# Pacing of the DMA-accumulated convolution taps and of weight splitting around the index-query projection

A Trainium2 kernel in Tile, reviewed for correctness before it was run.

## The reference

~~~python
import jax, jax.numpy as jnp
from jax import lax
import numpy as np
D_MODEL = 1024
BATCH = 1
SEQ = 256
DEPTH = 1
N_MEM = 256
CONV_CH = D_MODEL
CONV_WIDTH = 31
N_HEADS = 8
HEAD_DIM = D_MODEL // N_HEADS
ATTN_W = N_HEADS * HEAD_DIM
IDX_HEADS = 8
IDX_DIM = 64
TOPK_MAX = 256
Q_BLOCK = 128
X_HEADS = 4
X_HEAD_DIM = 128
X_W = X_HEADS * X_HEAD_DIM
D_FF = 4 * D_MODEL
EPS = 1e-6
IN_SIZES = (CONV_CH, CONV_CH, ATTN_W, ATTN_W, ATTN_W, IDX_HEADS * IDX_DIM, IDX_DIM, IDX_HEADS, D_MODEL, D_MODEL)
IN_WIDTH = sum(IN_SIZES)
kernel_name = "hybrid_conformer_dsa_gated_block"
def _rmsnorm(x, g):
    x32 = x.astype(jnp.float32)
    y = x32 * lax.rsqrt(jnp.mean(x32 * x32, axis=-1, keepdims=True) + EPS)
    return y.astype(x.dtype) * g
def _layernorm(x, g, b):
    x32 = x.astype(jnp.float32)
    mu = jnp.mean(x32, axis=-1, keepdims=True)
    xc = x32 - mu
    var = jnp.mean(xc * xc, axis=-1, keepdims=True)
    return (xc * lax.rsqrt(var + EPS)).astype(x.dtype) * g + b
def _split_cols(z, sizes):
    offs = []
    acc = 0
    for s in sizes[:-1]:
        acc += s
        offs.append(acc)
    return jnp.split(z, offs, axis=-1)
def _conformer_conv(a, gate, conv_w, conv_b, ln_g, ln_b, w_out):
    u = a * jax.nn.sigmoid(gate)
    u = lax.conv_general_dilated(
        u, conv_w[:, None, :].astype(u.dtype), window_strides=(1,),
        padding=[(CONV_WIDTH - 1, 0)], dimension_numbers=('NWC', 'WIO', 'NWC'),
        feature_group_count=CONV_CH) + conv_b
    u = jax.nn.silu(_layernorm(u, ln_g, ln_b))
    return u @ w_out
def _dsa_attention(q, k, v, qi, ki, wi):
    B, L = q.shape[0], q.shape[1]
    k_top = min(TOPK_MAX, L // 4)
    nb = L // Q_BLOCK
    key_pos = jnp.arange(L)
    ki32 = ki.astype(jnp.float32)
    def to_blocks(a):
        return a.reshape((B, nb, Q_BLOCK) + a.shape[2:]).swapaxes(0, 1)
    def block(args):
        qb, qib, wb, bi = args
        q_pos = bi * Q_BLOCK + jnp.arange(Q_BLOCK)
        causal = key_pos[None, :] <= q_pos[:, None]
        logits = jnp.einsum('bqhd,bsd->bqhs', qib.astype(jnp.float32), ki32) * (IDX_DIM ** -0.5)
        score = jnp.einsum('bqh,bqhs->bqs', wb.astype(jnp.float32), jax.nn.relu(logits))
        score = jnp.where(causal[None], score, -jnp.inf)
        _, idx = lax.top_k(score, k_top)
        valid = idx <= q_pos[None, :, None]
        k_sel = jax.vmap(lambda kb, ib: kb[ib])(k, idx)
        v_sel = jax.vmap(lambda vb, ib: vb[ib])(v, idx)
        s = jnp.einsum('bqhd,bqkhd->bhqk', qb.astype(jnp.float32), k_sel.astype(jnp.float32)) * (HEAD_DIM ** -0.5)
        s = jnp.where(valid[:, None], s, -jnp.inf)
        p = jax.nn.softmax(s, axis=-1)
        return jnp.einsum('bhqk,bqkhd->bqhd', p.astype(v.dtype), v_sel)
    out = lax.map(block, (to_blocks(q), to_blocks(qi), to_blocks(wi), jnp.arange(nb)))
    return out.swapaxes(0, 1).reshape(B, L, ATTN_W)
def _cross_attention(hn, memn, wq, wkv, wo):
    B, L, _ = hn.shape
    q = (hn @ wq).reshape(B, L, X_HEADS, X_HEAD_DIM)
    kv = memn @ wkv
    k, v = jnp.split(kv, 2, axis=-1)
    k = k.reshape(B, N_MEM, X_HEADS, X_HEAD_DIM)
    v = v.reshape(B, N_MEM, X_HEADS, X_HEAD_DIM)
    s = jnp.einsum('bshd,bmhd->bhsm', q.astype(jnp.float32), k.astype(jnp.float32)) * (X_HEAD_DIM ** -0.5)
    p = jax.nn.softmax(s, axis=-1)
    o = jnp.einsum('bhsm,bmhd->bshd', p.astype(v.dtype), v).reshape(B, L, X_W)
    return o @ wo
def setup_inputs(seed: int = 0) -> dict:
    key = jax.random.key(seed)
    ks = jax.random.split(key, 24)
    f32 = jnp.float32
    def w(k, shape, fan_in):
        return jax.random.normal(k, shape, f32) * (fan_in ** -0.5)
    def gain(k, shape):
        return 1.0 + 0.02 * jax.random.normal(k, shape, f32)
    def bias(k, shape):
        return 0.02 * jax.random.normal(k, shape, f32)
    return {
        "x": jax.random.normal(ks[0], (BATCH, SEQ, D_MODEL), f32),
        "mem": jax.random.normal(ks[1], (BATCH, N_MEM, D_MODEL), f32),
        "norm_mix_g": gain(ks[2], (DEPTH, D_MODEL)),
        "w_in": w(ks[3], (DEPTH, D_MODEL, IN_WIDTH), D_MODEL),
        "b_gate": bias(ks[4], (DEPTH, 2 * D_MODEL)),
        "conv_w": w(ks[5], (DEPTH, CONV_WIDTH, CONV_CH), CONV_WIDTH),
        "conv_b": bias(ks[6], (DEPTH, CONV_CH)),
        "conv_ln_g": gain(ks[7], (DEPTH, CONV_CH)),
        "conv_ln_b": bias(ks[8], (DEPTH, CONV_CH)),
        "w_conv_out": w(ks[9], (DEPTH, CONV_CH, D_MODEL), CONV_CH),
        "w_attn_out": w(ks[10], (DEPTH, ATTN_W, D_MODEL), ATTN_W),
        "w_mix_out": w(ks[11], (DEPTH, D_MODEL, D_MODEL), D_MODEL),
        "norm_x_g": gain(ks[12], (DEPTH, D_MODEL)),
        "norm_mem_g": gain(ks[13], (DEPTH, D_MODEL)),
        "wx_q": w(ks[14], (DEPTH, D_MODEL, X_W), D_MODEL),
        "wx_kv": w(ks[15], (DEPTH, D_MODEL, 2 * X_W), D_MODEL),
        "wx_o": w(ks[16], (DEPTH, X_W, D_MODEL), X_W),
        "norm_ffn_g": gain(ks[17], (DEPTH, D_MODEL)),
        "w_ff1": w(ks[18], (DEPTH, D_MODEL, D_FF), D_MODEL),
        "w_ff2": w(ks[19], (DEPTH, D_FF, D_MODEL), D_FF),
        "norm_final_g": gain(ks[20], (D_MODEL,)),
    }
def reference(x, mem, norm_mix_g, w_in, b_gate, conv_w, conv_b, conv_ln_g, conv_ln_b,
              w_conv_out, w_attn_out, w_mix_out, norm_x_g, norm_mem_g, wx_q, wx_kv, wx_o,
              norm_ffn_g, w_ff1, w_ff2, norm_final_g):
    B, L, _ = x.shape
    h = x
    for l in range(DEPTH):
        n = _rmsnorm(h, norm_mix_g[l])
        z = n @ w_in[l]
        c_a, c_g, q, k, v, qi, ki, wi, gc_logit, ga_logit = _split_cols(z, IN_SIZES)
        bg_conv, bg_attn = jnp.split(b_gate[l], 2)
        g_conv = jax.nn.sigmoid(gc_logit + bg_conv)
        g_attn = jax.nn.sigmoid(ga_logit + bg_attn)
        y_conv = _conformer_conv(c_a, c_g, conv_w[l], conv_b[l], conv_ln_g[l], conv_ln_b[l], w_conv_out[l])
        qh = q.reshape(B, L, N_HEADS, HEAD_DIM)
        kh = k.reshape(B, L, N_HEADS, HEAD_DIM)
        vh = v.reshape(B, L, N_HEADS, HEAD_DIM)
        qih = qi.reshape(B, L, IDX_HEADS, IDX_DIM)
        wih = wi * (IDX_HEADS ** -0.5)
        y_attn = _dsa_attention(qh, kh, vh, qih, ki, wih) @ w_attn_out[l]
        h = h + (g_conv * y_conv + g_attn * y_attn) @ w_mix_out[l]
        h = h + _cross_attention(_rmsnorm(h, norm_x_g[l]), _rmsnorm(mem, norm_mem_g[l]),
                                 wx_q[l], wx_kv[l], wx_o[l])
        hf = _rmsnorm(h, norm_ffn_g[l]) @ w_ff1[l]
        h = h + jnp.square(jax.nn.relu(hf)) @ w_ff2[l]
    return _rmsnorm(h, norm_final_g)
_drawn_inputs = setup_inputs
def setup_inputs(seed=0):
    import zlib
    import numpy as np
    out = dict(_drawn_inputs(seed))
    spreads = {}
    factors = {'norm_mix_g': 3.263,
     'b_gate': 8.0,
     'conv_b': 3.866,
     'conv_ln_g': 7.228,
     'conv_ln_b': 8.0,
     'norm_x_g': 8.0,
     'norm_mem_g': 8.0,
     'norm_ffn_g': 9.772,
     'norm_final_g': 8.86}
    for name, (base, spread) in spreads.items():
        noise = np.random.default_rng([zlib.crc32(name.encode()), seed]).standard_normal(out[name].shape)
        drawn = base * np.exp(spread * noise) if base else spread * noise
        out[name] = __import__('jax').numpy.asarray(drawn.astype(out[name].dtype))
    for name, factor in factors.items():
        out[name] = (out[name] * factor).astype(out[name].dtype)
    return out
~~~

## The kernel before

This version passed the check below.

Parts that the change does not touch are left out, as marked.

~~~python
from contextlib import ExitStack
import concourse.bass as bass
import concourse.tile as tile
from concourse import mybir
from concourse.masks import make_identity
from concourse._compat import with_exitstack
F32 = mybir.dt.float32
F32R = mybir.dt.float32r
BF16 = mybir.dt.bfloat16
AF = mybir.ActivationFunctionType
ALU = mybir.AluOpType
AX = mybir.AxisListType
PSUM = bass.MemoryType.PSUM
P = 128
D = 1024
S = 256
KT = D // P
EPS = 1e-6
TAPS = 31
NH = 8
HD = 128
XH = 4
K_TOP = 64
FREE = K_TOP
IDX_SCALE = float((8 ** -0.5) * (64 ** -0.5))
ATT_SCALE = float(HD ** -0.5)
NEG_FILL = -1.0e38
NEG_TAKEN = -3.4e38
NEG_BIAS = -1.0e30
STREAM = (
# ... lines 31 to 49 left out
INDEX = {c: n for n, c in enumerate(c for c in STREAM if c[0] != "ki")}
NK = 72
N_CHUNK = KT * S
HALVES = 6
EARLY = (3,)
QUADS = 12
BY_DMA = 3
PACE = 5
WHOLE = (("conv", 0),)
SEVEN = tuple(range(1, 14))
JOINED = 14
WIDE = (0, *range(4, 13))
ADDED = (4, 6, 8, 10, 11, 12, 13)
ALL_ADDED = 13
FIRST = STREAM.index(("f1", 2))
BY_HALVES = ()
# ... lines 66 to 98 left out
def block_kernel(ctx, tc, x, xt, mem, memt, wst, wki, vecs, convw, gout, out):
# ... lines 100 to 104 left out
    cst = ctx.enter_context(tc.tile_pool(name="cst", bufs=1))
    big = ctx.enter_context(tc.tile_pool(name="big", bufs=1))
    raws = ctx.enter_context(tc.tile_pool(name="raws", bufs=3))
    highs = ctx.enter_context(tc.tile_pool(name="highs", bufs=HALVES))
    lows = ctx.enter_context(tc.tile_pool(name="lows", bufs=HALVES))
    work = ctx.enter_context(tc.tile_pool(name="work", bufs=2))
    small = ctx.enter_context(tc.tile_pool(name="small", bufs=4))
    psum = ctx.enter_context(tc.tile_pool(name="psum", bufs=2, space=PSUM))
    def t8(name, dt=F32, shape=(P, KT, S)):
        return big.tile(list(shape), dt, tag="t8", bufs=12, name=name)
    def parts_t8(name, nkt=KT):
        return Parts([t8(f"{name}{c}", F32R, (P, 4, 2, S)) for c in range(nkt // 4)])
    def w2(name, dt=F32, shape=(P, 512)):
        return work.tile(list(shape), dt, tag="w2", bufs=8, name=name)
    def w4(name, dt=F32, shape=(P, KT, P)):
        return work.tile(list(shape), dt, tag="w4", bufs=2, name=name)
    def bank(tag, bufs, name):
        return psum.tile([P, 512], F32, tag=tag, bufs=bufs, name=name)
# ... lines 123 to 147 left out
    def load(parts=1):
# ... lines 149 to 152 left out
        fetch(c, t8(f"raw{c}", F32, (P, N_CHUNK)) if c in early else raws.tile([P, N_CHUNK], F32, tag="raw", name=f"raw{c}"),
              2 if key in BY_HALVES else parts)
        if key[0] == "f2" and key[1] in ADDED:
            t = sums_of[c] = t8(f"sums{c}", F32, (P, 4, 512))
            blocks = wst[INDEX[key]].rearrange("p (j n) -> p j n", j=4)
            nc.gpsimd.dma_start(t[:, 0:2, :], blocks[:, 0:4:3, :])
            if key[1] == ALL_ADDED:
                nc.gpsimd.dma_start(t[:, 2:4, :], blocks[:, 0:4:2, :])
            nc.gpsimd.dma_start(t[:, 0:2, :], blocks[:, 1:2, :].to_broadcast([P, 2, 512]), accum_op=ALU.add)
            if key[1] == ALL_ADDED:
                nc.gpsimd.dma_start(t[:, 2:4, :], t[:, 1:2, :].to_broadcast([P, 2, 512]), accum_op=ALU.add)
                nc.gpsimd.dma_start(t[:, 3, :], blocks[:, 0, :], accum_op=ALU.add)
        if key in WHOLE:
            whole[key] = raw_of[c].rearrange("p (k n) -> p k n", k=2 * KT)
        elif c < FIRST:
            high_jobs.extend(jobs_of(c))
        elif c == FIRST:
            high_jobs.extend(last_jobs())
    def release(key, c, q, last):
        if key[0] == "f1" and key[1] > 1:
            i = 4 if key[1] == 2 else key[1] + 1
            if key[1] != 3 and i < 16:
                fetch(STREAM.index(("f1", i)), raw_of[FIRST], 2, q)
        elif last and c not in early:
            load()
    def jobs_of(c):
        key = STREAM[c]
        if key[0] == "f2" and key[1] in SEVEN:
            return seven(key, c)
        n = KT * NK if key[0] == "ki" else N_CHUNK
        parts = 1 if key[0] == "ki" else 2
        ns = [slice(q * n // parts, (q + 1) * n // parts) for q in range(parts)]
        return [Stage((*key, q), lambda q=q: high(key, c, ns[q], q, q == parts - 1), slot=key != ("f2", 15),
                      needs=(key, q)) for q in range(parts)]
    def last_jobs():
        def of(kind, i):
            return jobs_of(STREAM.index((kind, i)))
        jobs = []
        for i in range(JOINED):
            one, two = of("f1", i + 2), of("f2", i)
            half = len(two) // 2
            jobs += [one[0], *two[:half], one[1], *two[half:]] if i < JOINED - 1 else [*two[:2], one[0], two[2], one[1], two[3]]
        for i in range(JOINED, 16):
            jobs += of("f2", i)
        return jobs
    class Stage:
        def __init__(self, key, high, steps=(), slot=True, needs=None):
            self.key, self.high, self.steps, self.slot, self.needs = key, high, list(steps), slot, needs
            if not slot:
                elsewhere.add(key)
        def here(self):
            return self.needs in landed
        def step(self):
            self.steps.pop(0)()
    def seven(key, c):
        def b():
            return raw_of[c].rearrange("p (k h n) -> p k h n", k=2, h=2)
        def flat():
            return raw_of[c].rearrange("p (j n) -> p j n", j=4)
        sums = []
        def outer():
            if c in sums_of:
                sums.append(sums_of[c])
                return
            sums.append(t8(f"sums{c}", F32, (P, 4, 512)))
            dve.tensor_tensor(out=sums[0][:, 0:2, :], in0=flat()[:, 0:4:3, :],
                              in1=flat()[:, 1:2, :].to_broadcast([P, 2, 512]), op=ALU.add)
        def inner(j):
            t = sums[0]
            if key[1] != ALL_ADDED:
                dve.tensor_tensor(out=t[:, j, :], in0=t[:, j - 1, :], in1=flat()[:, 2 * j - 4, :], op=ALU.add)
            if j == 3:
                release(key, c, 1, True)
        def stage(name, src_of, n, steps=()):
            def high():
                src = src_of()
                if steps:
                    both = t8(f"{name}{c}", F32R, (P, 2, 2, 512))
                    hi, lo = both[:, 0], both[:, 1]
                else:
                    hi = highs.tile([P, N_CHUNK // 2], F32R, tag="hi", name=f"hi{c}{name}")
                    lo = lows.tile([P, N_CHUNK // 2], F32R, tag="lo", name=f"lo{c}{name}")
                    hi, lo = (w[:, : n * 512].rearrange("p (j n) -> p j n", j=n) for w in (hi, lo))
                act(hi, src, AF.Copy)
                def low():
                    dve.tensor_tensor(out=lo, in0=src, in1=hi.bitcast(F32), op=ALU.subtract)
                    prepared[(*key, name)] = (hi, lo)
                low_jobs.append(low)
            return Stage((*key, name), high, steps, not steps, (key, 0))
        return [stage("left", lambda: b()[:, :, 0, :], 2), stage("last", lambda: flat()[:, 3:4, :], 1),
                stage("outer", lambda: sums[0][:, 0:2, :], 2, (outer,)),
                stage("inner", lambda: sums[0][:, 2:4, :], 2, (lambda: inner(2), lambda: inner(3)))]
    def high(key, c, ns, q, last):
        raw, n = raw_of[c], ns.stop - ns.start
        if (*key, q) in elsewhere:
            both = t8(f"both{c}_{q}", F32R, (P, 2, n))
            hi, lo = both[:, 0, :], both[:, 1, :]
        else:
            hi = highs.tile([P, N_CHUNK // 2], F32R, tag="hi", name=f"hi{c}_{q}")[:, :n]
            lo = lows.tile([P, N_CHUNK // 2], F32R, tag="lo", name=f"lo{c}_{q}")[:, :n]
        act(hi, raw[:, ns], AF.Copy)
        def low():
            dve.tensor_tensor(out=lo, in0=raw[:, ns], in1=hi.bitcast(F32), op=ALU.subtract)
            prepared[(*key, q)] = (hi, lo)
            release(key, c, q, last)
        low_jobs.append(low)
    def split_high():
        if high_jobs and high_jobs[0].here() and (not high_jobs[0].slot or nsplit[0] - nused[0] < HALVES - held[0]):
            job = high_jobs.pop(0)
            nsplit[0] += job.slot
            while job.steps:
                job.step()
            job.high()
    def split_low():
        if low_jobs:
            low_jobs.pop(0)()
        for job in high_jobs[:3]:
            if job.steps and job.here():
                job.step()
                break
    nsplit, nused, held = [0], [0], [1]
    def weights(kind, i, half, kt):
        key = (kind, i, half)
        while key not in prepared:
            split_high()
            split_low()
        nused[0] += key not in elsewhere
        return [w if kt is None else w.rearrange("p (k n) -> p k n", k=kt) for w in prepared.pop(key)]
    chains, fours, fill, turn, done, ended = [], [], [], [0], [], []
    added = [(1, 5000)] * 5 + [(2, 5000)] * 2 + [(2, 2500), (3, 3000)] * 5 + [(3, 5000)] * 8
    shifts = [*range(20, 13, -1), *(s for s in range(13, 8, -1) for _ in range(2)), *range(8, 0, -1)]
    add_next, ready, held_back = [0.0], {}, []
    def add_some():
        if added and added[0][0] in ready and pe.total >= add_next[0]:
            pair, pause = added.pop(0)
            add_next[0] = pe.total + pause
            ready[pair]()
            if pair not in [p for p, _ in added]:
                held_back.append((pe.total + 10000, pair))
        if held_back and pe.total >= held_back[0][0]:
            fill.extend(queues.pop(held_back.pop(0)[1]))
    def split_ahead():
        split_low()
        split_high()
    def tick():
        for c in list(chains):
            if next(c, "end") == "end":
                chains.remove(c)
        while (len(fill) > 1 or (fill and (len(ended) > 5 or nused[0] < 5))) and dve.total < pe.total - (1000 if len(done) < 4 else 0):
            fill_one()
        if fours and next(fours[0], "end") == "end":
            fours.clear()
        dve.total = max(dve.total, pe.total - 2000)
        add_some()
    def fill_one():
        some = [q for q in fill[:3] if q is not turn[0]] or fill
        q = some[0] if len(some[0]) < 10 and len(fill) > 3 else max(some, key=len)
        turn[0] = q
        q.pop(0)()
        if not q:
            fill.remove(q)
    def finish(chain):
        while chain in chains:
            tick()
    def start(gen):
        chains.append(gen)
        return gen
    def split(hi, lo, src):
        act(hi, src, AF.Copy)
        dve.tensor_tensor(out=lo, in0=src, in1=hi.bitcast(F32), op=ALU.subtract)
    def mm3(ps, ah, al, bh, bl, start, stop):
        pe.matmul(ps, ah, bh, start=start, stop=False)
        pe.matmul(ps, ah, bl, start=False, stop=False)
        pe.matmul(ps, al, bh, start=False, stop=stop)
    def mm_b(ps, wh, wl, x2, kt, start, stop):
        mm3(ps, wh, wl, x2.high(kt), x2.low(kt), start, stop)
    def tile_b(ps, w, x2, kts=range(KT), wide=False, late=False, back=False):
        ps = ps[: w[0].shape[2]]
        def lows(last):
            for kt in kts:
                pe.matmul(ps[:, S:], w[1][:, kt, :], x2.high(kt), start=False, stop=last and kt == KT - 1)
        if wide and not late:
            for kt in kts:
                pe.matmul(ps, w[0][:, kt, :], x2.both(kt), start=kt == 0, stop=back and kt == KT - 1)
                if back and kt == 0:
                    lows(False)
            if not back:
                lows(True)
            return
        for kt in kts:
            wh, wl = w[0][:, kt, :], w[1][:, kt, :]
            if not wide:
                mm_b(ps[:, :S], wh, wl, x2, kt, kt == 0, kt == KT - 1)
            elif kt == 0:
                pe.matmul(ps, wh, x2.both(kt), start=True, stop=False)
                pe.matmul(ps[:, S:], wl, x2.high(kt), start=False, stop=False)
            else:
                pe.matmul(ps[:, S:], wl, x2.high(kt), start=False, stop=False)
                pe.matmul(ps, wh, x2.both(kt), start=False, stop=kt == KT - 1)
    back = [False]
    def is_wide(kind, ct):
        return kind in ("f1", "qi", "gc", "ga", "ao", "xk", "q", "k") or (kind in ("mix", "co") and ct < 6)
    def tile_behind(ps, w, x2, row, back=False):
        both = ps.rearrange("p (a n) -> p a n", a=2)
        def lows(last):
            for kt in range(KT):
                pe.matmul(both[:, 1, row:], w[1][:, kt, :], x2.high(kt)[:, row:], start=False, stop=last and kt == KT - 1)
        for kt in range(KT):
            lo = row
            pe.matmul(both[:, :, lo:], w[0][:, kt, :], x2.behind(kt, lo), start=kt == 0, stop=back and kt == KT - 1)
            if back and kt == 0:
                lows(False)
        if not back:
            lows(True)
    def form_b(kind, i, x2, after, ps_of=ps_mm):
        for ct in range(2):
            w = weights(kind, i, ct, KT)
            if (kind, i, ct) != ("mix", 3, 1):
                split_ahead()
            ps = ps_of(f"ps_{kind}{i}{ct}")
            wide = is_wide(kind, 2 * i + ct)
            tile_b(ps, w, x2, wide=wide, back=back[0])
            back[0] = wide and not back[0]
            after(2 * i + ct, ps if wide else ps[:, :S])
            tick()
    def form_b_late(kind, i, x2, after, cuts=(KT - 1,), ps_of=None):
        ws, banks = [], []
        held[0] = 2
        for ct in range(2):
            ws.append(weights(kind, i, ct, KT))
            split_ahead()
            banks.append((ps_of or ps_mm)(f"ps_{kind}{i}{ct}"))
            tile_b(banks[ct], ws[ct], x2, range(cuts[0]), is_wide(kind, 2 * i + ct), True)
        for lo, hi in zip(cuts, (*cuts[1:], KT)):
            for ct in range(2):
                tile_b(banks[ct], ws[ct], x2, range(lo, hi), is_wide(kind, 2 * i + ct), True)
        for ct in range(2):
            after(2 * i + ct, banks[ct] if is_wide(kind, 2 * i + ct) else banks[ct][:, :S])
            tick()
        held[0] = 1
    def merge(dst, ps):
        act(dst, ps[:, S:], AF.Copy)
        yield
        dve.tensor_tensor(out=dst, in0=ps[:, :S], in1=dst, op=ALU.add)
    def merge_now(dst, ps):
        for _ in merge(dst, ps):
            pass
    def copy_out(dst, ps, now=False):
        if ps.shape[1] == S:
            act(dst, ps, AF.Copy)
        elif now:
            merge_now(dst, ps)
        else:
            start(merge(dst, ps))
    def copy_to(dst):
        return lambda ct, ps: copy_out(dst[:, ct, :], ps)
    g_first = cst.tile([P, KT], F32, name="g_first")
    nc.scalar.dma_start(g_first, vecs[:, 5 * KT : 6 * KT])
    x_rm = t8("x_rm", F32, (P, 2, D))
    for rb in range(2):
        nc.sync.dma_start(x_rm[:, rb, :], x[rb * P : (rb + 1) * P, :])
    vec = cst.tile([P, 72], F32, name="vec")
    nc.gpsimd.dma_start(vec, vecs)
    bgc, bga, cvb, lng, lnb, g_mix, g_mem, g_x, g_ffn = (vec[:, 8 * j : 8 * j + 8] for j in range(9))
    cw = cst.tile([P, KT, TAPS], F32, name="cw")
# ... lines 418 to 425 left out
    ident = cst.tile([P, P], F32, name="ident")
    make_identity(nc, ident)
    half = cst.tile([P, 2], F32, name="half")
    nc.gpsimd.memset(half, -0.5)
    onesd = cst.tile([P, P], F32, name="onesd")
    nc.gpsimd.memset(onesd, 1.0 / D)
    table = cst.tile([P, 1], F32, name="table")
# ... lines 433 to 441 left out
    def power(ms, name):
        rs = small.tile([P, 2], F32, tag="rs", name=f"rs_{name}")
# ... lines 444 to 448 left out
    def rsqrt(sums, name):
# ... lines 450 to 452 left out
        ms = small.tile([P, 2], F32, tag="ms", name=f"ms_{name}")
# ... lines 454 to 462 left out
    ss = small.tile([P, 2], F32, tag="ss", name="ss_n")
    ptn = [ps_acc(f"pt_n{c}") for c in range(4)]
    xg = t8("xg")
    ss2 = small.tile([P, 2], F32, tag="ss2", name="ss2_n")
# ... lines 467 to 497 left out
    for c in range(0, KT, 2):
        split(n2.high(c, 2), n2.low(c, 2), n_f[:, c : c + 2, :])
        if c == 2:
            act(rsb, rsb_n, AF.Copy)
    split_high()
    split_high()
    pe.total = dve.total = 0.0
    mem2 = parts_t8("mem_p")
    rs_m = cst.tile([P, 2], F32, name="rs_m")
    mrb = cst.tile([P, S], F32, name="mrb")
    def memory():
# ... lines 509 to 515 left out
        ss = small.tile([P, 2], F32, tag="ss", name="ss_m")
# ... lines 517 to 521 left out
        yield
        for kt in range(KT + 1):
            if kt < KT:
                act(mem2.high(kt), mem_t[:, kt, :], AF.Copy, scale=g_mem[:, kt : kt + 1])
            if kt > 0:
                j = kt - 1
                dve.scalar_tensor_tensor(out=mem2.low(j), in0=mem_t[:, j, :], scalar=g_mem[:, j : j + 1],
                                         in1=mem2.high(j).bitcast(F32), op0=ALU.mult, op1=ALU.subtract)
            yield
        act(mrb, spread(rs_m, "mrb"), AF.Copy)
    u = t8("u")
    acc = t8("acc")
    usum = cst.tile([P, S], F32, tag="sums", bufs=2, name="usum")
    def tap(t, s):
        def go():
            j = TAPS - 1 - s
            if s == 0:
                act(acc[:, t, :], u[:, t, :], AF.Identity, scale=cw[:, t, j : j + 1], bias=cvb[:, t : t + 1])
            else:
                dve.scalar_tensor_tensor(out=acc[:, t, s:], in0=u[:, t, : S - s], scalar=cw[:, t, j : j + 1],
                                         in1=acc[:, t, s:], op0=ALU.mult, op1=ALU.add)
        return go
    def settled(t):
        done.append(t)
        if len(done) == KT:
            norms.append(start(layer_norm()))
        if len(done) > 1:
            dve.tensor_tensor(out=usum, in0=usum if len(done) > 2 else acc[:, done[0], :],
                              in1=acc[:, t, :], op=ALU.add)
    def last_tap(t):
        def go():
            ended.append(t)
            if t // 4 not in by_four:
                settled(t)
        return go
    by_four = {1: range(31 - QUADS, 31)}
    def four_tiles(g):
        ts, taps = slice(4 * g, 4 * g + 4), by_four[g]
        sums = w4(f"four{g}", F32, (P, 4, S))
        ring = t8(f"ring{g}", F32, (P, 2, 4, S))
        for n, s in enumerate(taps):
            dst = ring[:, n % 2, :, s:] if n else sums[:, :, s:]
            for t in range(4):
                act(dst[:, t, :], u[:, 4 * g + t, : S - s], AF.Copy, scale=cw[:, 4 * g + t, TAPS - 1 - s : TAPS - s])
                if (4 * n + t) % PACE != PACE - 1:
                    yield
            if 0 < n < QUADS - BY_DMA:
                dve.tensor_tensor(out=sums[:, :, s:], in0=sums[:, :, s:], in1=dst, op=ALU.add)
            elif n:
                nc.gpsimd.dma_start(sums[:, :, s:], dst, accum_op=ALU.add)
        s = taps[0]
        for _ in range(4 if BY_DMA else 1):
            yield
        while added or held_back:
            yield
        dve.tensor_tensor(out=acc[:, ts, s:], in0=acc[:, ts, s:], in1=sums[:, :, s:], op=ALU.add)
        del by_four[g]
        for t in ended:
            if t // 4 == g:
                settled(t)
    queues, delays, products = {}, {}, []
    for s, (p, _) in zip(shifts, added, strict=True):
        delays.setdefault(p, []).append(s)
    def add_tap(pair, s):
        if not products:
            products.append(t8("products", F32, (P, 4, 2, S)))
            nc.gpsimd.memset(products[0][:, :, :, :TAPS], 0.0)
        products.append(s)
        prod = products[0][:, len(products) % 4, :, :]
        ts = slice(2 * pair, 2 * pair + 2)
        for a in range(2):
            t = 2 * pair + a
            act(prod[:, a, s:], u[:, t, : S - s], AF.Copy, scale=cw[:, t, TAPS - 1 - s : TAPS - s])
        nc.gpsimd.dma_start(acc[:, ts, :], prod, accum_op=ALU.add)
    def conv_tile(i, half):
        key = ("conv", i)
        w = weights("conv", i, half, KT) if key not in WHOLE else None
        split_ahead()
        if (i, half) == (0, 0):
            first_products(range(2, KT))
            return ps_first
        ps = (ps_turn if i > 0 else ps_mm)(f"ps_conv{i}{half}")
        if w:
            tile_b(ps, w, n2, wide=i > 0, back=back[0])
            back[0] = i > 0 and not back[0]
        else:
            for kt in range(KT):
                pe.matmul(ps[:, :S], whole[key][:, half * KT + kt, :], xg[:, kt, :], start=kt == 0, stop=kt == KT - 1)
        return ps
    def conv_in(i):
        psg = conv_tile(i, 0)
        sg = w2(f"sg{i}", F32, (P, S))
        if i:
            merge_now(sg, psg)
        else:
            dve.tensor_tensor(out=sg, in0=psg[:, :S], in1=rsb, op=ALU.mult)
        act(sg, sg, AF.Sigmoid)
        tick()
        psa = conv_tile(i, 1)
        if i:
            merge_now(u[:, i, :], psa)
        else:
            dve.tensor_tensor(out=sg, in0=sg, in1=rsb, op=ALU.mult)
        dve.tensor_tensor(out=u[:, i, :], in0=u[:, i, :] if i else psa[:, :S], in1=sg, op=ALU.mult)
        tick()
        tap(i, 0)()
        queue = [tap(i, s) for s in range(1, TAPS) if s not in (*delays.get(i // 2, ()), *by_four.get(i // 4, ()))]
        queue.append(last_tap(i))
        if i // 2 not in delays:
            fill.append(queue)
        else:
            queues.setdefault(i // 2, []).append(queue)
            if i % 2:
                delay = iter(delays[i // 2])
                ready[i // 2] = lambda: add_tap(i // 2, next(delay))
        if ("conv", i) in WHOLE:
            split_low()
            load()
    for i in range(4):
        conv_in(i)
        if i == 1:
            start(memory())
    qi_t = t8("qi_t", F32, (P, 4, S))
    def query_part(dst, ps):
        both = ps.rearrange("p (a n) -> p a n", a=2)[:, :, FREE:]
        act(dst, both[:, 1, :], AF.Copy)
        yield
        dve.tensor_tensor(out=dst, in0=both[:, 0, :], in1=dst, op=ALU.add)
    for ct in range(4):
        w = weights("qi", ct // 2, ct % 2, KT)
        split_low()
        if ct < 3:
            split_high()
        ps = ps_turn(f"ps_qi{ct}")
        tile_behind(ps, w, n2, FREE, ct % 2 == 1)
        start(query_part(qi_t[:, ct, FREE:], ps))
        if ct == 2:
            dve.memset(qi_t[:, :, :FREE], 0.0)
        tick()
    assert not back[0]
    wk = weights("ki", 0, 0, KT)
    split_ahead()
    ps = ps_mm("ps_ki")
    tile_b(ps, wk, n2)
    for j in range(2):
        act(ki2[j * 64 : j * 64 + 64, :], ps[:64, :S], AF.Copy)
    wi_t = w2("wi_t", F32, (P, S))
    act(wi_t[64:NK, :], ps[64:NK, :S], AF.Copy, scale=IDX_SCALE)
    tick()
    wi = cst.tile([P, 2, 8], F32, name="wi")
    bias = [picked[:, :P], picked[:, P : 3 * P]]
    def causal(t, qb, value):
        tail = t[:, qb * P :]
        nc.gpsimd.affine_select(out=tail, in_=tail, pattern=[[-1, P]], compare_op=ALU.is_ge, fill=value,
                                base=0, channel_multiplier=1)
    def choose(qb, score):
        def turn(r):
            def go():
                m8 = small.tile([P, 8], F32, tag="m8", name=f"m8_{qb}_{r}")
                dve.max(out=m8, in_=score)
                dve.match_replace(out=score, in_to_replace=m8, in_values=score, imm_value=NEG_TAKEN)
                dve.total += 250
            return go
        def mask():
            rows = slice(0 if qb else FREE, P)
            dve.tensor_scalar(bias[qb][rows], score[rows], -3.3e38, NEG_BIAS, ALU.is_gt, ALU.mult)
            causal(bias[qb], qb, NEG_BIAS)
        return [turn(r) for r in range(K_TOP // 8)] + [mask]
    def index_scores():
        ps = ps_aux("ps_wi")
        for rb in range(2):
            pe.transpose(ps[:, rb * 8 : rb * 8 + 8], wi_t[64:NK, rb * P : rb * P + P], ident[64:NK, 64:NK])
        dve.tensor_copy(wi, ps[:, :16].rearrange("p (r h) -> p r h", r=2))
        for qb in range(2):
            nk = P * (qb + 1)
            score = picked[:, (3 + qb) * P : (3 + qb) * P + nk]
            per = 512 // nk
            for g in range(4 // per):
                banks = [ps_acc(f"ps_idx{qb}{g}{j}").rearrange("p (a n) -> p a n", a=per) for j in range(2)]
                for a in range(per):
                    for j in range(2):
                        rows = slice(64 * j, 64 * j + 64)
                        pe.matmul(banks[j][:, a, :], qi_t[rows, per * g + a, qb * P : qb * P + P], ki2[rows, :nk],
                                  start=True, stop=True)
                for j in range(2):
                    rl = w2(f"rl{qb}{g}{j}", F32, (P, per, nk))
                    act(rl, banks[j], AF.Relu)
                    yield
                    for a in range(per):
                        h = 2 * (per * g + a) + j
                        if h == 0:
                            dve.tensor_scalar(score, rl[:, a, :], wi[:, qb, 0:1], None, ALU.mult)
                        else:
                            dve.scalar_tensor_tensor(out=score, in0=rl[:, a, :], scalar=wi[:, qb, h : h + 1], in1=score,
                                                     op0=ALU.mult, op1=ALU.add)
            causal(score, qb, NEG_FILL)
            yield
            fill.insert(0, choose(qb, score))
    start(index_scores())
    for i in range(4, 8):
        conv_in(i)
    fours.append(four_tiles(1))
    gc_t, ga_t = t8("gc_t"), t8("ga_t")
    def gate(t, ps, b):
        src = ps
        if ps.shape[1] > S:
            yield from merge(t, ps)
            yield
            src = t
        act(t, src, AF.Sigmoid, bias=b)
    for kind, dst, b in (("gc", gc_t, bgc), ("ga", ga_t, bga)):
        for i in range(4):
            form_b(kind, i, n2, lambda ct, ps: start(gate(dst[:, ct, :], ps, b[:, ct : ct + 1])), ps_turn)
    def form_a(kind, hf, x2, dst, scale):
        accs = [ps_acc(f"ps_{kind}{hf}{rb}") for rb in range(2)]
        for q in range(4):
            wh, wl = weights(kind, 2 * hf + q // 2, q % 2, 2)
            split_ahead()
            for rb in range(2):
                rows = slice(rb * P, rb * P + P)
                for k in range(2):
                    kt = 2 * q + k
                    mm3(accs[rb], x2.high(kt)[:, rows], x2.low(kt)[:, rows], wh[:, k, :], wl[:, k, :],
                        kt == 0, kt == KT - 1)
                if q == 3:
                    act(dst[:, rb, hf * 512 : hf * 512 + 512], accs[rb], AF.Copy, scale=scale[rb])
            tick()
    v_rm = t8("v_rm", F32, (P, 2, D))
    for hf in range(2):
        form_a("v", hf, n2, v_rm, (1.0, 1.0))
        if hf == 0:
            act(table, table, AF.Exp)
    u2, norms = [], []
    def layer_norm():
        u2.append(parts_t8("u_p"))
        mub = ps_mm("ps_mub")[:, :S]
        pe.matmul(mub, onesd, usum, start=True, stop=True)
        mub = mub.unsqueeze(1).to_broadcast([P, 2, S])
        vs = w2("vs", F32, (P, 2, S))
        pairs = [slice(2 * c, 2 * c + 2) for c in range(4)]
        for c, cs in enumerate(pairs):
            dve.tensor_tensor(out=acc[:, cs, :], in0=acc[:, cs, :], in1=mub, op=ALU.subtract)
            sq = vs if c == 0 else w2(f"sq_vr{c}", F32, (P, 2, S))
            act(sq, acc[:, cs, :], AF.Square)
            if c > 1:
                dve.tensor_tensor(out=vs, in0=vs, in1=before, op=ALU.add)
            before = sq
            if c == 1:
                yield
        yield
        dve.tensor_tensor(out=vs, in0=vs, in1=before, op=ALU.add)
        dve.tensor_tensor(out=vs[:, 0, :], in0=vs[:, 0, :], in1=vs[:, 1, :], op=ALU.add)
        yield
        rs = rsqrt(vs[:, 0, :], "vr")
        yield
        while len(headed) < NH:
            yield
        act(table, table, AF.Silu)
        rsb = spread(rs, "rsb").unsqueeze(1).to_broadcast([P, 2, S])
        for c in range(5):
            if c < 4:
                dve.tensor_tensor(out=acc[:, pairs[c], :], in0=acc[:, pairs[c], :], in1=rsb, op=ALU.mult)
                for t in (2 * c, 2 * c + 1):
# ... lines 785 to 794 left out
    def head(h, q, k):
# ... lines 796 to 802 left out
        mx = small.tile([P, 2], F32, tag="mx", name=f"mx{h}")
        sm = small.tile([P, 2], F32, tag="sm", name=f"sm{h}")
# ... lines 805 to 835 left out
    def qk(name):
        return big.tile([P, 2, S], F32, tag="qk", bufs=4, name=name)
# ... lines 838 to 858 left out
    for i in range(4):
        form_b("ao", i, o2, lambda ct, ps: start(gate_branch(ct, ps)), ps_turn)
    assert not added and not held_back
    while fours:
        tick()
# ... lines 864 to 885 left out
    class Squares:
# ... lines 887 to 909 left out
        def by_row(self, ps, parts, exponent=-0.5):
# ... lines 911 to 914 left out
            ms = small.tile([P, 2], F32, tag="ms", name=f"ms_{self.name}")
# ... lines 916 to 948 left out
    sc = small.tile([P, 2], F32, tag="sc", name="sc")
    nsc = small.tile([P, 2], F32, tag="nsc", name="nsc")
    ox2 = parts_t8("ox_p", XH)
    qx = t8("qx", F32, (P, XH, S))
    def cross_rstd():
# ... lines 954 to 957 left out
        ms = small.tile([P, 2], F32, tag="ms", name="ms_cx")
# ... lines 959 to 963 left out
    class Head:
# ... lines 965 to 971 left out
        def largest(self):
            self.mx = small.tile([P, 2], F32, tag="mx", name=f"xmx{self.h}")
            dve.tensor_reduce(out=self.mx, in_=self.ps, axis=AX.X, op=ALU.max)
        def exps(self):
            h, mx = self.h, self.mx
            dve.tensor_tensor(out=mx, in0=mx, in1=nsc, op=ALU.mult)
            self.sm = small.tile([P, 2], F32, tag="sm", name=f"xsm{h}")
# ... lines 979 to 1029 left out
    query(2)
    split_ahead()
    hs[0].scaled()
    hs[1].scaled()
    hs[0].transposed()
    q3 = query(3, kts=range(4))
    split_ahead()
    hs[2].scores(ps_acc)
    hs[2].largest()
# ... lines 1039 to 1048 left out
    w = weights("xo", 0, 0, 1)
    split_ahead()
    hs[3].scaled()
    cross_out(w, 0, range(4))
    hs[1].values()
    split_ahead()
    cross_out(w, 0, range(4, KT))
    hs[2].values()
    hs[3].transposed()
    split_ahead()
    w = weights("xo", 0, 1, 1)
    split_ahead()
    cross_out(w, 1, range(4))
    hs[3].values()
    act(table, table, AF.Sqrt)
    cross_out(w, 1, range(4, KT))
    split_ahead()
    def form_c_last(kind, i, dst, x2, ks, after):
        w = [weights(kind, i, k, 1) for k in range(2)]
# ... lines 1068 to 1207 left out
    def half_of(x, half):
        c = x.c
        if c not in SEVEN:
            w = weights("f2", c, half, 1)
            split_ahead()
            left, right = slice(0, 512), slice(512, D)
            product("2", x.row(half, 0), w, 0, left)
# ... lines 1215 to 1222 left out
    TERMS = {"left": (("1", 0), ("2", 2)), "last": (("3", 6),), "outer": (("5", 4), ("7", 3)), "inner": (("6", 5), ("4", 1))}
    def seventh(x, name):
        w = weights("f2", x.c, name, None)
        split_ahead()
        for j, (bank_name, part) in enumerate(TERMS[name]):
            product(bank_name, x.of(part), w, j)
    def first(x, side, wide):
        ps = ps_mm(f"ps_f{x.c}{side}")
        w = weights("f1", x.c, side, KT)
        split_ahead()
        tile_b(ps, w, f2, wide=wide)
        x.after(side, ps if wide else ps[:, :S])
# ... lines 1235 to 1237 left out
    ss = small.tile([P, 2, 3], F32, tag="sso", name="ss_o")
    rs = small.tile([P, 2], F32, tag="rso", name="rs_o")
# ... lines 1240 to 1278 left out
    for c in range(JOINED):
# ... lines 1280 to 1286 left out
        if c in (0, 1):
            split_ahead()
        half_of(x, 0)
        first(later, 1, wide)
# ... lines 1291 to 1293 left out
    minus = small.tile([P, 2], F32, tag="minus", name="minus")
# ... lines 1295 to 1299 left out
    seventh(x, "outer")
    split_ahead()
    tick()
    first(later, 1, False)
    dve.tensor_scalar(minus, r, -1.0, None, ALU.mult)
    seventh(x, "inner")
    add_to(0, 0, 512, v, r)
    split_ahead()
    tick()
    ws = {}
# ... lines 1310 to 1375 left out
def kernel(**inputs):
# ... lines 1377 to 1393 left out
    args = [nc.dram_tensor(f"in_{n}_dram", a.shape, mybir.dt.from_np(a.dtype), kind="ExternalInput").ap()
            for n, a in arrays.items()]
    args.append(nc.dram_tensor("out_0_dram", (2, P, D), F32, kind="ExternalOutput").ap())
# ... lines 1397 to 1402 left out
~~~

## The change

The edit retunes how background work is woven between projection matmuls. The first convolution tap added by an accumulating DMA is held until the PE cost counter reaches 33000, past the index-query stage, instead of starting as soon as tiles 2 and 3 exist. The index-query loop now prepares one weight half ahead on every trip through `split_ahead()`, including the fourth. Both changes aim at smoother ACT, DMA and PE overlap with unchanged arithmetic.

~~~diff
--- before.py
+++ after.py
@@ -280,9 +280,9 @@
         return [w if kt is None else w.rearrange("p (k n) -> p k n", k=kt) for w in prepared.pop(key)]
     chains, fours, fill, turn, done, ended = [], [], [], [0], [], []
     added = [(1, 5000)] * 5 + [(2, 5000)] * 2 + [(2, 2500), (3, 3000)] * 5 + [(3, 5000)] * 8
     shifts = [*range(20, 13, -1), *(s for s in range(13, 8, -1) for _ in range(2)), *range(8, 0, -1)]
-    add_next, ready, held_back = [0.0], {}, []
+    add_next, ready, held_back = [33000.0], {}, []
     def add_some():
         if added and added[0][0] in ready and pe.total >= add_next[0]:
             pair, pause = added.pop(0)
             add_next[0] = pe.total + pause
@@ -648,11 +648,9 @@
         yield
         dve.tensor_tensor(out=dst, in0=both[:, 0, :], in1=dst, op=ALU.add)
     for ct in range(4):
         w = weights("qi", ct // 2, ct % 2, KT)
-        split_low()
-        if ct < 3:
-            split_high()
+        split_ahead()
         ps = ps_turn(f"ps_qi{ct}")
         tile_behind(ps, w, n2, FREE, ct % 2 == 1)
         start(query_part(qi_t[:, ct, FREE:], ps))
         if ct == 2:
~~~

## The check

The check is the build for the chip, then a run in the instruction-level simulator with its race detector on. The run must end, and the outputs must be finite and agree with the reference within bounds. The ways it can end:

A. it passes
B. a data race: two accesses to the same memory (SBUF, PSUM or DRAM) that nothing orders, a PSUM bank conflict among them
C. a semaphore race: a wait that different increments can meet, or an increment or clear that is not ordered with a wait and can change what the wait sees
D. deadlock or hang: instructions wait on each other for ever, whether the build finds the cycle, the simulator stops, or the run times out
E. NaN or inf turns up in an output or on the way
F. wrong values: finite, but they differ from the reference by more than the check allows
G. a read of memory that was never written or still holds another tile's data, or an access out of bounds
H. the build refuses the kernel: no space, an operand or instruction that the hardware rules do not allow, or a check of the builder such as low-precision accumulation
I. the chip stops the program with an error

## The review, before the run

**1. Python-time schedule and its assertion (least trusted).** `assert not added and not held_back` follows the `ao` projections, so a later start could trip it.
- There are 25 entries in `added`. The 24 pauses between them sum to 97500.
- `add_some` runs once per `tick`. A wide tile streams 8 × 768 columns, about 2560 ns at 2.4 GHz. A 5000 or 3000 pause therefore costs two ticks and a 2500 pause costs one.
- That gives about 110 µs from first to last entry. Starting at 33–36 µs, the last tap goes out near 145 µs. `held_back` adds 10000 and a tick, so it empties around 155–165 µs.
- - PE cost to the end of `ao`, in µs: conv about 42, qi and ki 10, index scores up to 5, gates 41, v 20, q and k 41, xk and xv 20, ao 20, plus the heads. That totals about 200–215.
- The margin shrinks by about 10 µs but stays positive. The cost counter's code is not shown, so this is an estimate.

**2. Fill queues.** Pair 1's taps enter `fill` near 64 µs instead of 53. Tiles 0 and 1 (60 taps) and the two `choose` queues cover most of the gap. `choose` gets preference again once pair 1 arrives (`len(fill) > 3`), well before the heads near 120 µs. Pair 3 leaves only five DVE taps per tile, because 13 go by DMA and 12 by `four_tiles`. These fit in the head and `ao` phases.

**3. `four_tiles` and `layer_norm`.** The wait `while added or held_back: yield` ends once the assertion holds, so `while fours: tick()` terminates. Tiles 4–7 settle either from `ended` or later in `last_tap`. `settled` counts to `KT` whatever the order. `start(layer_norm())` only queues the generator, so the last `usum` add is still emitted first.

**4. `products` ring.** Shifts still fall monotonically (20 down to 1), so `prod[:, a, :s]` stays zero from the memset of `[:TAPS]`. The four-deep reuse is the same tile region, and Tile orders ACT's write after the earlier DMA's read. Reads of `u` and the accumulation into `acc` come after `ready` is set, hence after `tap(i, 0)` initialises both tiles.

**5. Accumulating DMAs on `acc`.** The DMAs and DVE taps touch overlapping bytes, but Tile tracks every access and places the semaphores. Nothing is hand-synchronised. Only emission order moves, so sums round differently at fp32 level.

**6. `t8` slots (12).** `products` is now first written after `mem2`'s first tile rather than before it. Around 33 µs the visible live set is n2 (2), mem_t, mem2 (2), u, acc, qi_t and products, about 9. Near the heads the pool is tight, so an `o2` tile may wait for `products`, `ring1` or `u`. Their releases need taps and DMAs, which take no `t8` slot and do not read `o2`, but under `tc.manual_schedule()` one written after that `o2` write on its engine would still be held up behind it. A stall is possible, but no cycle was found.

**7. The extra `split_high` at ct 3.** The guard `nsplit[0] - nused[0] < HALVES - held[0]` caps outstanding halves at 5 of 6 slots. A new half n takes the slot of half n−6 ≤ nused−2, whose matmuls are already emitted; the half just popped is never displaced. `job.here()` still demands that the raw half has been fetched. `weights("ki", ...)` finds its key in stream order, so its loop ends.

**8. Carry-over of the longer lead.** The pipeline may run one half further ahead through conv, gates and heads. `form_b_late` sets `held[0] = 2`, capping both versions at 4. If it runs before the FFN, as seems likely, the two converge before the slot-free FFN jobs that take `t8` tiles.

**9. PSUM and numerics.** `tile_behind` flags and bank choice are unchanged, and `assert not back[0]` is unaffected. The top-k inputs are identical, so selection does not move. No shape, dtype or operand changes.

Chances: A 83%, B 2%, C 1%, D 5%, E 1%, F 3%, G 1%, H 4%, I 0%.

Forecast: A.

## The result

The version passed the check. It also gave the right result on a Trainium2 chip.

## An earlier try

An earlier version of this change gave wrong values:

~~~text
output 0 (1, 256, 1024): relative error 5.522e-02 (under 2e-2 is asked for); farthest at (0, 11, 169): -24.075016021728516 for -3.0586977005004883
~~~

From that version to this one:

~~~diff
--- before.py
+++ after.py
@@ -273,21 +273,21 @@
     nsplit, nused, held = [0], [0], [1]
     def weights(kind, i, half, kt):
         key = (kind, i, half)
         while key not in prepared:
             split_high()
             split_low()
         nused[0] += key not in elsewhere
         return [w if kt is None else w.rearrange("p (k n) -> p k n", k=kt) for w in prepared.pop(key)]
     chains, fours, fill, turn, done, ended = [], [], [], [0], [], []
-    added = [(1, 5000)] * 6 + [(2, 5000)] * 2 + [(2, 2500), (3, 3000)] * 5 + [(3, 5000)] * 9
-    shifts = [*range(21, 13, -1), *(s for s in range(13, 8, -1) for _ in range(2)), 14, *range(8, 0, -1)]
-    add_next, ready, held_back = [0.0], {}, []
+    added = [(1, 5000)] * 5 + [(2, 5000)] * 2 + [(2, 2500), (3, 3000)] * 5 + [(3, 5000)] * 8
+    shifts = [*range(20, 13, -1), *(s for s in range(13, 8, -1) for _ in range(2)), *range(8, 0, -1)]
+    add_next, ready, held_back = [33000.0], {}, []
     def add_some():
         if added and added[0][0] in ready and pe.total >= add_next[0]:
             pair, pause = added.pop(0)
             add_next[0] = pe.total + pause
             ready[pair]()
             if pair not in [p for p, _ in added]:
                 held_back.append((pe.total + 10000, pair))
         if held_back and pe.total >= held_back[0][0]:
             fill.extend(queues.pop(held_back.pop(0)[1]))
~~~

## Which parts matter

Each of these was run through the same check:

- the change without its part at lines 284 to 284 (from `add_next, ready, held_back = [0.0], {}, []`) of the kernel before: passed the check
- the change without its part at lines 652 to 654 (from `split_low()`) of the kernel before: passed the check

## Why

**The `products` ring.** This is the place the earlier try decides. `add_tap` sends a whole ring slot, columns below `s` included: `nc.gpsimd.dma_start(acc[:, ts, :], prod, accum_op=ALU.add)`. ACT writes only `prod[:, a, s:]`. The single memset of `[:TAPS]` is the only thing that ever zeroes the head. A slot comes round every four adds (`len(products) % 4`), so each new shift must not exceed the shift four adds earlier.

In this version `shifts` is 20 to 14, then 13 to 9 twice each, then 8 to 1. It never rises, so each write covers all that the slot's last user wrote, and the columns below still hold zeros. `add_some` pops only the head of `added`, so adds go out in exactly this order.

The earlier try had a `14` after the two nines. It is the 19th add, in slot 20 % 4 = 0. The 15th add last used that slot, with shift 10 for pair 2. Columns 10 to 13 therefore still held pair 2's products and were added into `acc` of pair 3. The later stages apart from the attention over keys work row by row, and the convolution result does not enter that attention, so rows 10 to 13 should be wrong. The tool's farthest element is at row 11.

**Start time and extra split.** The run with `[0.0]` and `split_ahead()` passed. The run with `[33000.0]` and the old loop passed. The kernel before had `[0.0]` with the same two lists, and passed. So the change of lists was enough to cure the earlier try, and the change of start time was not needed for it.

**Draining before the assertion.** `assert not added and not held_back` must hold after a later start. The pass shows that it does. `four_tiles` waits at `while added or held_back: yield`, which is then over, so `while fours: tick()` ends. A start late enough to leave entries in `added` would stop the build at the assertion; not run.

**Weight halves.** The guard `nsplit[0] - nused[0] < HALVES - held[0]` allows a split that takes a slot, while `held[0]` is 1 as it is here, only with fewer than five halves outstanding of six slots. Half n then needs at least n−4 halves popped, so it takes the slot of half n−6, never that of the half just popped. In the index-query loop `weights` pops, `split_ahead()` runs, and `tile_behind` follows. A cap looser by one could put the new ACT write, in code order, ahead of the matmuls that read the popped half in that slot; not run.

**Accumulating DMAs and DVE taps on `acc`.** The DMA page of the Trainium skill says another DMA's write, plain or accumulating, that lands between an accumulate's read and its write is lost. `tap(i, 0)()` comes before `ready` is set, so `acc` is initialised first in code order. All accesses are to Tile's tiles, and Tile places the waits.

**Not settled.** No run moved the `14` alone, nor tried shift 21 or the two extra adds without it. The PE cost counter is left out, so the drain margin in microseconds remains an estimate. Nothing shown says whether the edit made the kernel faster.

## On a chip

This version also gave the right result on a Trainium2 chip, so the simulator pass was confirmed there. What stays open is timing that varies between runs, chiefly the accumulating DMAs beside other accesses to `acc`: the DMA page of the Trainium skill says to wait for the earlier DMA's semaphore, and the waits that were generated are not shown.

## The review in hindsight

The forecast was right. The step that counted most was "Shifts still fall monotonically (20 down to 1), so `prod[:, a, :s]` stays zero from the memset of `[:TAPS]`." That is exactly the condition the earlier try broke with its late `14`, and the review found it from `add_tap` and `shifts` alone.

The slot argument also holds: "A new half n takes the slot of half n−6 ≤ nused−2" follows from the guard and closes the extra `split_high`. The run with only that part in place passed.

The review gave least trust to the assertion on `added` and `held_back`. It worked the pauses out (97500 over 24 gaps, about 110 µs once rounded up to ticks) and said plainly that the cost counter is not shown. The pass shows the assertion held, though not by how much. That ranking is fair for this edit, which moves the start time and leaves `shifts` untouched.

## What to carry to other kernels

Where a ring slot is zeroed once and later users write only its tail but send the whole of it, check that each user's start is no greater than that of the slot's previous user. Do so whenever the list that sets the order is edited: one entry out of order can add stale data without any error. When a change moves only the start of such a sequence, check also that it still drains before the code that asserts or waits for its end. The row of the worst element can be compared with the columns a suspected stale slot would have left.
